# A change to a kernel

A Trainium2 kernel in raw Bass. Each change is traced through the code before it is run; then its result is given, and at the end why.

## The inputs

From the reference program:

~~~python
D_MODEL = 1024
BATCH = 1
SEQ = 512
DEPTH = 1
D_MIX = D_MODEL
RWKV_WIDTH = D_MIX // 2
RWKV_HEAD_DIM = 64
RWKV_HEADS = RWKV_WIDTH // RWKV_HEAD_DIM
DECAY_LORA = 64
ICLR_LORA = 64
GATE_LORA = 128
GLA_V_WIDTH = D_MIX - RWKV_WIDTH
GLA_HEADS = 4
GLA_DV = GLA_V_WIDTH // GLA_HEADS
GLA_DK = GLA_DV // 2
GLA_K_WIDTH = GLA_HEADS * GLA_DK
GLA_GATE_LORA = 16
GLA_TAU = 16.0
GLA_CHUNK = 16
N_GROUPS = 4
EXPERTS_PER_GROUP = 8
N_EXPERTS = N_GROUPS * EXPERTS_PER_GROUP
TOP_K = 2
D_EXPERT = 512
MOE_BLOCK = 128
RMS_EPS = 1e-6
RWKV_GN_EPS = 64e-5
RWKV_SPLITS = (RWKV_WIDTH, RWKV_WIDTH, RWKV_WIDTH, DECAY_LORA, DECAY_LORA, ICLR_LORA, ICLR_LORA, GATE_LORA)
GLA_SPLITS = (GLA_K_WIDTH, GLA_K_WIDTH, GLA_V_WIDTH, GLA_GATE_LORA, GLA_GATE_LORA, GLA_V_WIDTH)
RWKV_COLS = sum(RWKV_SPLITS)
D_IN_PROJ = RWKV_COLS + sum(GLA_SPLITS)
DEPTH_2 = 2
GRID_W = 64
CTX_LEN = 256
N_EVEN = (DEPTH_2 + 1) // 2
N_ODD = DEPTH_2 // 2
RNN_WIDTH = D_MODEL // 2
LRU_HEADS = 8
LRU_C = 8.0
def setup_inputs(seed=0):
    out = dict(first_inputs(seed))
    for name, value in second_inputs(seed + 1).items():
        if name != "x":
            out[name + "_2"] = value
    return out
def setup_inputs(seed=0):
    import zlib
    import numpy as np
    out = dict(_drawn_inputs(seed))
    spreads = {}
    factors = {'rw_a0_f': 2.746,
     'rw_a0_b': 2.721,
     'rw_ln_b': 4.363,
     'moe_b_coarse': 6.249,
     'moe_b_fine': 4.809,
     'conv_a_b_2': 3.578,
     'lru_br_2': 64.0,
     'lru_bi_2': 40.948,
     'conv_b_b_2': 8.0,
     'filt_freq_2': 2.812,
     'cf_b1_2': 8.0,
     'cf_dw_b_2': 8.0,
     'cf_ln_g_2': 2.759,
     'cf_ln_b_2': 32.71,
     'cf_b2_2': 24.053,
     'rw_w2_f': 3.108,
     'rw_w2_b': 2.674,
     'norm2_g_2': 2.678}
    for name, (base, spread) in spreads.items():
        noise = np.random.default_rng([zlib.crc32(name.encode()), seed]).standard_normal(out[name].shape)
        drawn = base * np.exp(spread * noise) if base else spread * noise
        out[name] = jnp.asarray(drawn.astype(out[name].dtype))
    for name, factor in factors.items():
        out[name] = (out[name] * factor).astype(out[name].dtype)
    return out
~~~

## The kernel

This version passes the check below. Parts that the changes do not touch are left out, as marked.

~~~python
import math
from contextlib import ExitStack
import numpy as np
import concourse.bass as bass
from concourse import mybir
ALU = mybir.AluOpType
ACT = mybir.ActivationFunctionType
F32 = mybir.dt.float32
F32R = mybir.dt.float32r
I32 = mybir.dt.int32
U32 = mybir.dt.uint32
AX = mybir.AxisListType
P = 128
D = 1024
KD = D // P
T = 512
KT = T // P
RMS_EPS = 1e-6
# ... lines 19 to 33 left out
PAIRS = 2
# ... lines 35 to 47 left out
MOD_BUFS = 3
# ... lines 49 to 54 left out
SOURCE_AT, PARTS_AT = 39136, (55520, 71904)
SLOTS_AT = (88288, 104672, 121056, 137440, 153824)
RAW_AT, ROUTE_AT = 207072, 170208
EXTRA_AT = (192768, 223456)
FIRST_W_AT = (RAW_AT, SLOTS_AT[3], SLOTS_AT[4])
EVEN_W_AT = (RAW_AT, SLOTS_AT[1], SLOTS_AT[2])
GAIN_AT, FEW_AT = 223456, 227552
NORM_AT = {"parts": (121152, 170304), "w": (104768, 137536, 153920), "pad": 186688, "mod_w": 192896, "mod_silu": (205184,), "rows": 209280,
# ... lines 63 to 69 stand in the diff
OVER_AT = {"wg": 88288, "wu": 121152, "wd": 170304, "rest": SOURCE_AT}
class Signal:
    def __init__(self, sem):
        self.sem, self.n = sem, 0
    def up(self, by=1):
        self.n += by
        return self.sem, by
class Since:
    def __init__(self, counter, ahead=0):
        self.counter, self.base = counter, counter.n + ahead
    def up(self, by=1):
        return self.counter.up(by)
    def at(self, n):
        return self.counter.sem, self.base + n
class Columns:
    def __init__(self):
        self.start, self.parts, self.n = {}, [], 0
# ... lines 87 to 94 left out
        return np.ascontiguousarray(np.concatenate(self.parts, axis=1))
def pack_vectors(a):
    cols = Columns()
    def put(name, v, rows=P):
# ... lines 99 to 139 left out
    tok, to = row % RW_CHUNK, np.arange(RW_CHUNK)[None, :]
# ... lines 141 to 153 left out
def hyena_tables():
# ... lines 155 to 165 left out
    inverse = (np.concatenate([np.cos(angle).T, np.sin(angle).T], axis=0) / T).astype(np.float32)
    return {"hy_z": np.ascontiguousarray(z.T[:, token]), "hy_window": np.ascontiguousarray(window[token]), "hy_spectrum": spectrum, "hy_inverse": inverse}
def build(nc, A, out, vec_at, const_at):
    ctx = ExitStack()
    with ctx:
        def signal(name):
            return Signal(ctx.enter_context(nc.semaphore(name)))
        names = {}
        def sbuf(stack, name, shape, dt=F32):
            names[name] = names.get(name, 0) + 1
            if names[name] > 1:
                name = f"{name}_{names[name]}"
            return stack.enter_context(nc.sbuf_tensor("s_" + name, shape, dt))
        def place(name, at, shape, dt=F32):
            names[name] = names.get(name, 0) + 1
            return nc.alloc_sbuf_tensor_at(f"s_{name}_{names[name]}", shape, dt, offset=at)
        ps = ctx.enter_context(nc.psum_tensor("ps", [P, 8, 512], F32))
        xT = sbuf(ctx, "xT", [P, KD, T])
# ... lines 184 to 188 left out
        ident, ones, head_ones, before, spread = (table(n, P) for n in ("ident", "ones", "head_ones", "before", "spread"))
        slots, experts, overflows = table("slots", SLOTS), table("experts", N_EXP1), table("overflows", N_OVER)
        first4, first8 = table("first4", 4), table("first8", 8)
        def vcol(name, k, n=1):
            at = vec_at[name] + k
            return vec[:, at:at + n]
# ... lines 195 to 205 left out
        lo_done = signal("lo_done")
        stored = signal("stored")
        norm_squared = signal("norm_squared")
        norm_summed = signal("norm_summed")
        norm_sums_here = signal("norm_sums_here")
        norm_ms = signal("norm_ms")
        norm_root = signal("norm_root")
        norm_diag = signal("norm_diag")
        norm_spread = signal("norm_spread")
        norm_dst = signal("norm_dst")
        norm_hi = signal("norm_hi")
        norm_lo = signal("norm_lo")
        def vlink(ins):
            ins.then_inc(*dve_step.up())
            nc.vector.wait_ge(dve_step.sem, dve_step.n)
# ... lines 221 to 225 left out
        class SplitWeights:
            def __init__(self, st, units, at=None):
# ... lines 228 to 248 left out
            def load(self, eng, first, end=None):
                for i in range(first, len(self.units) if end is None else end):
                    self.load_unit(eng, i)
# ... lines 252 to 261 left out
            def split_lo(self, pool, first, end=None):
                for i in range(first, len(self.units) if end is None else end):
                    at = slice(0, self.cols[i])
                    pool.wait_ge(hi_done.sem, self.h0 + i + 1)
                    nc.gpsimd.tensor_tensor(self.lo[:, i % 2, :, at], self.raw[:, i % 2, :, at], self.hi[:, i % 2, :, at].bitcast(F32), ALU.subtract).then_inc(lo_done.sem, 1)
            def split_lo_unit(self, dve, i):
                if i >= len(self.units):
                    return
                at = slice(0, self.cols[i])
                dve.wait_ge(hi_done.sem, self.h0 + i + 1)
                nc.vector.tensor_tensor(self.lo[:, i % 2, :, at], self.raw[:, i % 2, :, at], self.hi[:, i % 2, :, at].bitcast(F32), ALU.subtract).then_inc(lo_done.sem, 1)
# ... lines 273 to 337 left out
        def finish_modulation(l):
            vlink(nc.vector.tensor_tensor(mods[l][:], mods[l][:], vcol("b_mod_2", MOD_COLS * l, MOD_COLS), ALU.add))
            for j, (norm, part) in enumerate((("norm1_g_2", 1), ("norm2_g_2", 4))):
                nc.vector.scalar_tensor_tensor(scaled[l][:, j, :], mods[l][:, 8 * part:8 * part + 8], 1.0, vcol(norm, 8 * l, 8), ALU.add, ALU.mult)
# ... lines 342 to 350 left out
        def square_weights(at, w_dram):
            w = w_dram.rearrange("(k p) n -> p k n", p=P)
            return SplitWeights(None, [[(0, w[:, :, c:c + UNIT_COLS])] for c in range(0, D, UNIT_COLS)], at)
# ... lines 354 to 407 left out
                    def _(pool):
                        nc.gpsimd.memset(pad[:], 0.0).then_inc(*pool_out.up())
# ... lines 410 to 571 left out
                def _(act):
                    for j, (src, dst, n) in enumerate(jobs):
                        if j % 2:
                            act.wait_ge(mm_done.sem, m0 + j + 1)
                            nc.scalar.activation(dst[:, n, :], ps[:, j % 8, 0:src.shape[1] * P], ACT.Copy).then_inc(*act_evac.up())
                @block.vector
                def _(dve):
                    for j, (src, dst, n) in enumerate(jobs):
                        if j % 2 == 0:
                            dve.wait_ge(mm_done.sem, m0 + j + 1)
                            nc.vector.tensor_copy(dst[:, n, :], ps[:, j % 8, 0:src.shape[1] * P]).then_inc(*dve_evac.up())
# ... lines 583 to 601 left out
                    def _(sp):
                        for to, name in ((w2[0:64, :], "rw_w2_f"), (w2[64:128, :], "rw_w2_b"), (a2[0:64, :], "rw_a2_f"), (a2[64:128, :], "rw_a2_b")):
                            sp.dma_start(to, A[name]).then_inc(*here.up(16))
                        sp.dma_start(g2[:], A["rw_g2"]).then_inc(*gate_here.up(16))
                        sp.wait_ge(*here.at(64))
                        sp.wait_ge(*gate_here.at(16))
# ... lines 608 to 727 left out
        def rwkv_scan(bufs, v_, y, masks, side):
            C, N_STEP, BLK, TOP = RW_CHUNK, T // RW_CHUNK, 2 * CT, RW_LEVELS - 1
# ... lines 730 to 738 left out
            def part(ap, l, which):
                return ap.rearrange("p h (m two b) -> p h m two b", two=2, b=2 ** l)[:, :, :, which, :]
# ... lines 741 to 777 left out
            with ExitStack() as st:
                pe_did, dve_did, act_did, pool_did = (signal("rw_" + n) for n in ("pe", "dve", "act", "pool"))
                later = Modulation(st, side, at=(SCAN_AT["mod_w"], SCAN_AT["mod_silu"]))
                with nc.Block() as block:
                    @block.sync
                    def _(sp):
                        later.load(sp)
# ... lines 785 to 892 left out
                                    pool.wait_ge(dve_did.sem, done_at[("S", j - 1, 0, 0)][1])
# ... lines 894 to 911 left out
                    def _(dve):
                        tt, sided = nc.vector.tensor_tensor, 0
                        dve.wait_ge(pool_did.sem, 1)
                        for i, job in enumerate(jobs):
# ... lines 916 to 919 left out
                            X, Z, N, RB, RK = (x[j % 2] for x in (X2, Z2, N2, RB2, RK2))
# ... lines 921 to 962 left out
                    def _(sp):
                        ahead.load(sp, 0, 2)
                    @block.gpsimd
                    def _(pool):
                        ahead.split_lo(pool, 0, 2)
                        ahead.early = True
# ... lines 969 to 986 left out
                    def _(act):
                        ahead.split_hi(act, 0)
                        ahead.split_hi(act, 1)
                        act.wait_ge(dve_out.sem, v0 + CT + 1)
                        nc.scalar.activation(sq[:, 0, :], sq[:, 0, :], ACT.Sqrt).then_inc(*act_out.up())
# ... lines 992 to 1011 left out
        def gla_mixer(q, k, v, sums, back, og, o, both):
            NT, C, N, HALF = 2, GLA_CHUNK, GLA_N, GLA_SUB
# ... lines 1014 to 1207 left out
        class Region:
            def __init__(self, at):
                self.at = at
            def take(self, name, shape, dt=F32):
                got = place(name, self.at, shape, dt)
                self.at += -(-4 * math.prod(shape[1:]) // 32) * 32
                return got
# ... lines 1215 to 1235 left out
        class Residual:
            BANKS, LOGITS, SUMS = 6, 6, 7
# ... lines 1238 to 1457 left out
                def _(sp):
                    R.sync_weights(sp, A["moe_w_route"], A["moe_b_route"], R.row_bias[0:1, :])
                    R.sync_ring(sp, load_ahead)
                @block.gpsimd
                def _(pool):
                    R.gpsimd(pool)
# ... lines 1464 to 1568 left out
                def _(sp):
                    R.sync_weights(sp, A["router_2"][l], A["router_2"][l].rearrange("(p k) e -> p k e", p=P), w_dealt[:])
                    R.sync_ring(sp, load_ahead, True)
                @block.gpsimd
                def _(pool):
                    R.gpsimd(pool)
# ... lines 1575 to 1591 left out
                def _(act):
                    R.scalar_tiles(act)
                    act.wait_ge(dve_out.sem, v0 + 1)
                    nc.scalar.activation(lg[:], lg[:], ACT.Exp).then_inc(*act_out.up())
                    R.scalar_rows(act, 0, 2 * KT)
# ... lines 1597 to 1623 left out
        moe_scattered = signal("moe_scattered")
        moe_added = signal("moe_added")
        moe_tail_in = [signal(f"moe_tail_in{j}") for j in range(4)]
        def experts_pass(tag, ring, h_hi, h_lo, rankm, wts, n_exp, w_gate, w_up, w_down, ff, out_gate, shift=None, extra=None):
# ... lines 1628 to 1635 left out
            LAST_OUT = (0, 1, 2, 3, 6, 7, 4, 5)
# ... lines 1637 to 1644 left out
            Q = n_groups * PAIRS
# ... lines 1646 to 1693 left out
            first = Since(moe_first)
            eaten = Since(moe_eaten)
            half_done = Since(moe_half_done)
            scattered, added = moe_scattered.n, moe_added.n
# ... lines 1698 to 1706 left out
            def load(sp, i, group):
                s = slot(i, group == 0)
                for unit, a, b in pieces(s):
                    sp.dma_start(unit, source(i, group * 2 * PAIRS)[:, a:b]).then_inc(extra_in.sem if s is None else unit_in[s].sem, 16)
            def load_quarter(sp, i, group, q):
                s = slot(i, group == 0)
                at = slice(q * 1024, (q + 1) * 1024)
                sp.dma_start(ring[s][:, at], source(i, group * 2 * PAIRS)[:, at]).then_inc(unit_in[s].sem, 16)
            def load_tail(sp, i, q):
                _, p, half, x = units[i]
                e = (n_groups - 1) * 2 * PAIRS + (2 * p + x)
                to = ring[slot(i, False)][:, q * 2048:(q + 1) * 2048].rearrange("p (j d) -> p j d", d=512)
# ... lines 1719 to 1725 stand in the diff
                XG = place(tag + "_XG", SOURCE_AT + 2 * one_hot_bytes, [P, KD, GS])
                GT = region.take(tag + "_GT", [P, T], F32R)
# ... lines 1728 to 1763 left out
                def gathered_by_dve(b, bank):
                    to, got = gathered(b, bank)
                    if shift is None:
                        return nc.vector.tensor_copy(to, got)
                    return nc.vector.tensor_tensor(to, got, shift(b * per_bank, per_bank).unsqueeze(2).to_broadcast([P, per_bank, GS]), ALU.add)
# ... lines 1769 to 1774 stand in the diff
                    else:
                        ins = nc.vector.scalar_tensor_tensor(xT[:, d, :], ps[:, bank, :], out_gate(d), xT[:, d, :], ALU.mult, ALU.add)
                    ins.then_inc(moe_added.sem, 1)
                with nc.Block() as block:
                    @block.sync
                    def _(sp):
# ... lines 1781 to 1793 left out
                        for part in range(len(in_quarters) // 2):
                            for k in range(k_per):
                                if k < k_per - 1:
                                    sp.wait_ge(*eaten.at(part * (k_per - 1) + k + 1))
                                else:
                                    sp.wait_ge(mm.sem, job_at[("gate", 0, part, halves - 1)])
# ... lines 1800 to 1803 left out
                                refill(j, g)
                        if scalar_also is not None:
# ... lines 1806 to 1811 stand in the diff
                            def after_adds(p, n):
                                pe.wait_ge(moe_added.sem, g * (PAIRS * KD) + (added + (p - 1) * KD + n))
# ... lines 1814 to 1863 left out
                            for p in range(PAIRS):
# ... lines 1865 to 1928 left out
                                if last_group and p == PAIRS - 1:
# ... lines 1930 to 1932 left out
                                    for half in range(2):
                                        for f in range(nj):
# ... lines 1935 to 1937 left out
                                            if half == 1 and f == nj // 2:
                                                after_act("hi", p, 0)
                                                after_dve("lo", p, 0)
                                                after_adds(p, KD)
                                                for d in range(4):
# ... lines 1943 to 1952 stand in the diff
                                        after_act("turned", p, part)
                                        for half in range(2):
# ... lines 1955 to 1966 left out
                    def _(act):
# ... lines 1968 to 1970 left out
                        def group(g, last_group):
                            def after_pe(*job):
                                act.wait_ge(mm.sem, g * NM + job_at[job])
                            for p in range(PAIRS):
# ... lines 1975 to 1977 left out
                                for fh in parts:
                                    after_pe("turn", p, fh)
                                    nc.scalar.activation(hidT[:, fh * 4:(fh + 1) * 4, :], ps[:, fh, :].rearrange("p (f s) -> p f s", f=4), ACT.Copy).then_inc(act_did.sem, 1)
                                if not (last_group and p == PAIRS - 1):
                                    after_pe("down", p, halves - 1)
# ... lines 1983 to 1988 stand in the diff
                                for b in range(0, n_gb, 2):
# ... lines 1990 to 1992 left out
                            group(g, False)
# ... lines 1994 to 1999 stand in the diff
                        for b in range(1, n_gb, 2):
                            dve.wait_ge(*first.at(b + 1))
# ... lines 2002 to 2004 left out
                        def group(g, first_group=False, last_group=False):
# ... lines 2006 to 2009 left out
                            def back(p, which):
                                for d in which:
                                    dve.wait_ge(moe_scattered.sem, g * (PAIRS * KD) + (scattered + (p - 1) * KD + d + 1))
                                    add_output(d, OUT + d % 4)
                            for p in range(PAIRS):
# ... lines 2015 to 2030 left out
                                if p == PAIRS - 1 and not last_group:
                                    one_hots(g * (2 * PAIRS) + 2 * PAIRS, lambda: dve.wait_ge(dve_did.sem, V0 + g * NV + dve_at[("onehot",)]))
                                for half in range(2):
# ... lines 2034 to 2039 stand in the diff
                                    gathered_by_dve(b, b).then_inc(dve_did.sem, 1)
                        group(0, first_group=True)
# ... lines 2042 to 2050 stand in the diff
        def overflow_pass(h_hi, h_lo, rankm, wts, over_one, over_first, over_int, vector_ahead):
            wg = A["moe_w_gate"].rearrange("e (p k) f -> e p k f", p=P)
            wu = A["moe_w_up"].rearrange("e (p k) f -> e p k f", p=P)
# ... lines 2054 to 2081 left out
                def _(pool):
                    nc.gpsimd.memset(hid[:], 0.0).then_inc(mm.sem, 1)
                    pool.wait_ge(mm.sem, 1)
                    nc.gpsimd.memset(G[:], 0.0).then_inc(dve_did.sem, 1)
# ... lines 2086 to 2138 left out
                                act.wait_ge(mm.sem, o * NP + p_at["gate"] + 1)
# ... lines 2140 to 2161 left out
                                done("shift", V.tensor_tensor(r_o[:], r_o[:], over_first[:, bass.ds(o, 1)].to_broadcast([P, KT]), ALU.subtract))
# ... lines 2163 to 2181 left out
        class EvenInputs:
            BANKS = (4, 0, 1, 2, 3, 7, 5, 6)
            SUMS, SPREAD, SPREAD_X = 7, 5, 6
            COLS = (4, 5, 6, 7, 0, 1, 2, 3) + tuple(range(8, 20))
            N_CT, HC = CTX // P, 4
            def __init__(self, at):
# ... lines 2188 to 2194 left out
            def scalar_ahead(self, act):
                squares = place("ctx_sq", self.at["dst"], [P, self.N_CT, D])
# ... lines 2197 to 2206 left out
            def run(self, gate, xa, hy, gates, rate, state, jobs):
# ... lines 2208 to 2210 left out
                square = place("even_sq", at["parts"][1], [P, KD, T])
# ... lines 2212 to 2242 left out
                tiles += [("gate", q, pair_, None) for q in range(2) for pair_ in range(CT)]
                tiles += [("x", u, half, self.COLS[2 * u + half]) for u in range(2, 10) for half in range(2)]
                nth = {t: i for i, t in enumerate(tiles)}
                convs = [i for i, t in enumerate(tiles) if t[0] != "gate" and t[3] >= 4]
# ... lines 2247 to 2261 left out
                    def _(sp):
                        M.load(sp)
# ... lines 2264 to 2521 left out
                def _(sp):
                    for dst, src in ((z[:], A["hy_z"]), (w1[:], A["filt_w1_2"]), (w2[:], A["filt_w2_2"])):
                        sp.dma_start(dst, src).then_inc(*hidden_in.up(16))
                    for dst, src in ((w3[:], A["filt_w3_2"]), (win[:], A["hy_window"].rearrange("(t p) c -> p t c", p=P)),
                                     (spec[:], A["hy_spectrum"].rearrange("(t p) f -> p t f", p=P))):
                        sp.dma_start(dst, src).then_inc(*tables_in.up(16))
# ... lines 2528 to 2669 left out
                    def _(sp):
                        if not ahead.loaded:
                            sp.dma_start(inv[:], A["hy_inverse"].rearrange("(f p) t -> p f t", p=P)).then_inc(inv_here.sem, 16)
                            ahead.load(sp, 0, 2)
                            ahead.loaded = True
# ... lines 2675 to 2749 left out
        class TokenFactors:
            def __init__(self, region, sums, turned, spread, ahead=0):
# ... lines 2752 to 2761 left out
            def tensor_sum(self, k, x):
                last = nc.tensor.matmul(self.sums, ones[:, 0:1], x, start=(k == 0), stop=(k == KD - 1))
                if k == KD - 1:
                    last.then_inc(*self.summed.up())
# ... lines 2766 to 2773 left out
            def scalar_row(self, act):
                act.wait_ge(*self.summed.at(1))
                nc.scalar.activation(self.row[:], self.sums, ACT.Copy).then_inc(*self.row_here.up())
            def scalar_root(self, act):
                act.wait_ge(*self.ms_done.at(1))
                nc.scalar.activation(self.root[:], self.ms[:], ACT.Sqrt).then_inc(*self.root_done.up())
            def vector_factors(self, dve):
                V = nc.vector
                dve.wait_ge(*self.summed.at(2))
                V.tensor_scalar(self.ms[:], self.turned, 1.0 / D, RMS_EPS, ALU.mult, ALU.add).then_inc(*self.ms_done.up())
# ... lines 2784 to 2800 stand in the diff
            def bank(m, half):
                return ps[:, 2 * (m % SETS) + half, :]
            with nc.Block() as block:
                @block.sync
                def _(sp):
                    W.load(sp, loaded)
                    W.all_split(sp)
                    ahead.load(sp, 0, 2)
# ... lines 2809 to 2814 stand in the diff
                        pe.wait_ge(mixed.sem, m + 1)
# ... lines 2816 to 2827 stand in the diff
                    for m in range(KD):
                        W.ready(pe, m)
                        if m >= SETS:
                            pe.wait_ge(gated.sem, m - SETS + 1)
                        if m == 0:
                            for last in W.product_pair([bank(0, 0), bank(0, 1)], 0, parts, slice(0, T), lambda k: pe.wait_ge(*in_lo.at(k + 1))):
                                last.then_inc(*mm_done.up())
                        else:
                            for half in range(2):
                                W.product(bank(m, half), m, half * P, parts, slice(0, T)).then_inc(*mm_done.up())
# ... lines 2838 to 2841 left out
                    for c in range(KD):
                        pe.wait_ge(ln_squared.sem, c + 1)
                        L.tensor_sum(c, u[:, c, :])
                    L.tensor_turn(pe)
# ... lines 2846 to 2855 stand in the diff
                        act.wait_ge(*in_dst.at(k + 1))
                        nc.scalar.activation(parts[0][:, k, :], u[:, k, :], ACT.Identity, bias=shift(k)).then_inc(*in_hi.up())
                    for m in range(KD):
# ... lines 2859 to 2861 left out
                        nc.scalar.activation(sig[:, m % 2, :], bank(m, 1), ACT.Sigmoid, bias=vcol("cf_b1_2", KD + m)).then_inc(*act_out.up())
# ... lines 2863 to 2865 left out
                    for c in range(KD):
                        act.wait_ge(centred.sem, c + 1)
                        nc.scalar.activation(u[:, c, :], acc[:, c, :], ACT.Square).then_inc(ln_squared.sem, 1)
# ... lines 2869 to 2874 left out
                def _(dve):
                    V = nc.vector
                    def tap(k, m):
                        return vcol("cf_dw_w_2", k * KD + m)
# ... lines 2879 to 2887 stand in the diff
                        if k < KD:
# ... lines 2889 to 2895 stand in the diff
                        W.split_lo_unit(dve, m + 2)
                        dve.wait_ge(gated.sem, m + 1)
                        vlink(V.tensor_scalar(acc[:, m, :], u[:, m, :], tap(mid, m), vcol("cf_dw_b_2", m), ALU.mult, ALU.add))
# ... lines 2899 to 2905 left out
                    dve.wait_ge(meaned.sem, 1)
                    for c in range(KD):
                        V.tensor_tensor(acc[:, c, :], acc[:, c, :], ps[:, MEAN, :], ALU.subtract).then_inc(centred.sem, 1)
                    ahead.split_lo_unit(dve, 0)
                    L.vector_factors(dve)
                    ahead.split_lo_unit(dve, 1)
                    ahead.early = True
# ... lines 2913 to 2964 stand in the diff
        mods = [sbuf(ctx, f"mod_l{l}", [P, 48]) for l in range(2)]
        mod_c = sbuf(ctx, "mod_ctx", [P, 24])
        scaled = [sbuf(ctx, f"scaled_l{l}", [P, 2, KD]) for l in range(2)]
        with ExitStack() as blk1:
# ... lines 2969 to 3012 left out
            with ExitStack() as moe:
                h_hi = sbuf(moe, "h_hi1", [P, KT, D], F32R)
                h_lo = sbuf(moe, "h_lo1", [P, KT, D], F32R)
                few = Region(GAIN_AT)
# ... lines 3017 to 3022 left out
                with ExitStack() as experts_part:
                    ring = ring_slots(FIRST_W_AT)
                    load_ahead, run = experts_pass("m1", ring, h_hi, h_lo, rankm, wts, N_EXP1, A["moe_w_gate"], A["moe_w_up"], A["moe_w_down"], 512, None)
# ... lines 3026 to 3029 left out
                    N = EvenInputs(NORM_AT)
                    run(region, lambda: count_overflows(region, cnt, over_one, over_first, over_int), N.load_ahead, N.scalar_ahead)
                overflow_pass(h_hi, h_lo, rankm, wts, over_one, over_first, over_int, N.vector_ahead)
        def part(l, j):
# ... lines 3034 to 3040 stand in the diff
                few = Region(FEW_AT)
                rankm = few.take("rankm_c", [P, KT, N_EXP2])
                wts = few.take("wts_c", [P, KT, N_EXP2])
                ring = ring_slots(EVEN_W_AT if l == 0 else FIRST_W_AT)
                load_ahead, run = experts_pass(f"c{l}", ring, h_hi, h_lo, rankm, wts, N_EXP2, A["exp_w1_2"][l], A["exp_w3_2"][l], A["exp_w2_2"][l], FF2, out_gate, shift, [place("extra_unit", at, [P, n]) for at, n in zip(EXTRA_AT, (3072, 1024))])
# ... lines 3046 to 3052 stand in the diff
            hy = sbuf(mixers, "hy", [P, 3 * CT, T])
            spec = sbuf(mixers, "spec", [P, KT, T])
            Kc = place("Kc", EVEN_AT["Kc"], [P, KT, HYENA_ORDER, HYENA_WIDTH])
# ... lines 3056 to 3065 left out
            W = square_weights(EVEN_W_AT, A["w_out_2"])
            for o in range(HYENA_ORDER):
                to = cat[:, CT:2 * CT, :] if o == HYENA_ORDER - 1 else hy[:, 0:CT, :]
# ... lines 3069 to 3075 stand in the diff
            at = vec_at["final_g_2_row"]
# ... lines 3077 to 3088 stand in the diff
    gw2 = np.zeros((32, 2, 256), np.float32)
    gw2[0:16, 0], gw2[16:32, 1] = a["gla_gw2_f"][0], a["gla_gw2_b"][0]
# ... lines 3091 to 3112 left out
def kernel(**inputs):
# ... lines 3114 to 3117 left out
    A = {name: nc.dram_tensor(f"in_{name}", v.shape, mybir.dt.from_np(v.dtype), kind="ExternalInput").ap() for name, v in ins.items()}
# ... lines 3119 to 3122 left out
~~~

## The check

Each version is built for the chip and then run in the instruction-level simulator with its race detector on. The run must end, and the outputs must be finite and agree with the reference within bounds. A version can fail by a data race, a semaphore race, a deadlock, NaN or inf, wrong values, a read of memory that it has not written, or a refusal by the build. The simulator fills memory that was never written with NaN and refuses most reads of bytes that still belong to an earlier tile.

## Change 1, to the kernel above

~~~diff
--- before.py
+++ after.py
@@ -63,7 +63,7 @@
            "diag": 217472, "few": 226752, "two": 222592, "ctx_parts": (55520, 63712), "xc": 71904, "hc": 76000, "dst": 47328, "spread": 76000,
            "r": 47328, "i": 80096, "th": 209280, "h": 217472}
 CF_EARLY = 1
-CONF_AT = {"parts": (71904, 88288), "w": (198880, 170304, 104672), "sig": 121056, "inverse": 125152, "factors": 125664}
+CONF_AT = {"u": PARTS_AT[0], "parts": (71904, 88288), "w": (198880, 170304, 104672), "sig": 121056, "inverse": 125152, "factors": 125664, "last_factors": 129824}
 SCAN_AT = {"mod_w": 215904, "mod_silu": (90720, 84576)}
 EVEN_AT = {"r": 104768, "i": 121152, "th": 137536, "h": 153920, "Kc": 170304, "Ks": 186688, "filters": 203072,
            "both": 47328, "sum1": 88288, "diff1": 96576, "conv": 88288, "inv": 96480, "even": 224000}
@@ -1719,7 +1719,7 @@
                 sp.dma_start(to, wd[e, :, q * 4:(q + 1) * 4, half * 512:(half + 1) * 512]).then_inc(*tail_in[2 * half + q].up(16))
             def load_ahead(sp, i):
                 load(sp, i, 0)
-            def run(region, aside=None, load_also=None, scalar_also=None):
+            def run(region, aside=None, load_also=None, scalar_also=None, closing=None):
                 one_hot_bytes = 4 * KT * GS
                 G = place(tag + "_G", SOURCE_AT, [P, KT, GS], F32R)
                 Gw = place(tag + "_Gw", SOURCE_AT + one_hot_bytes, [P, KT, GS])
@@ -1769,6 +1769,8 @@
                 def scatter(d, bank):
                     nc.tensor.matmul(ps[:, bank, :], Y_hi[:, d * P:(d + 1) * P], GT[:], start=True, stop=False)
                     nc.tensor.matmul(ps[:, bank, :], Y_lo[:, d * P:(d + 1) * P], GT[:], start=False, stop=True).then_inc(moe_scattered.sem, 1)
+                def last_added(d):
+                    return moe_added.sem, added + (Q - 1) * KD + d + 1
                 def add_output(d, bank):
                     if out_gate is None:
                         ins = nc.vector.tensor_tensor(xT[:, d, :], ps[:, bank, :], xT[:, d, :], ALU.add)
@@ -1806,6 +1808,8 @@
                             sp.wait_ge(mm.sem, (n_groups - 1) * NM + job_at[("up", PAIRS - 1, halves - 1, halves - 1)])
                         if load_also is not None:
                             load_also(sp)
+                        if closing is not None:
+                            closing.sync(sp)
                     @block.tensor
                     def _(pe):
                         def group(g, first_group=False, last_group=False):
@@ -1943,10 +1947,14 @@
                                                     scatter(d, LAST_OUT[d])
                                             last = down(w, f, f * 512 if halves == 2 else f * D + half * 512, half)
                                         last.then_inc(*half_done.up())
+                                    if closing is not None:
+                                        closing.tensor_first(pe, last_added)
                                     after_act("hi", p, 1)
                                     after_dve("lo", p, 1)
                                     for d in range(4, KD):
                                         scatter(d, LAST_OUT[d])
+                                    if closing is not None:
+                                        closing.tensor_last(pe, last_added)
                                 else:
                                     for part in parts:
                                         w = [unit("down", p, part, x) for x in range(2)]
@@ -1983,6 +1991,8 @@
                                 act.wait_ge(dve_did.sem, V0 + g * NV + dve_at[("slot_weight", p)])
                                 for half in range(2):
                                     if last_group and p == PAIRS - 1:
+                                        if half == 1 and closing is not None:
+                                            closing.scalar_first(act, last_added)
                                         act.wait_ge(*half_done.at(half + 1))
                                     nc.scalar.activation(Y_hi[:, half * 512:(half + 1) * 512], ps[:, DOWN + half, :], ACT.Copy, scale=w_slot[:]).then_inc(act_did.sem, 1)
                             if not last_group:
@@ -1994,6 +2004,8 @@
                         group(n_groups - 1, True)
                         if scalar_also is not None:
                             scalar_also(act)
+                        if closing is not None:
+                            closing.scalar_last(act, last_added)
                     @block.vector
                     def _(dve):
                         one_hots(0, lambda: dve.wait_ge(dve_did.sem, 1))
@@ -2034,6 +2046,10 @@
                                     after_act("hi", p, half)
                                     at = slice(half * 512, (half + 1) * 512)
                                     nc.vector.scalar_tensor_tensor(Y_lo[:, at], ps[:, DOWN + half, :], w_slot[:], Y_hi[:, at].bitcast(F32), ALU.mult, ALU.subtract).then_inc(dve_did.sem, 1)
+                                    if last_group and p == PAIRS - 1:
+                                        for d in range(4 * half, 4 * half + 4):
+                                            dve.wait_ge(moe_scattered.sem, scattered + (Q - 1) * KD + d + 1)
+                                            add_output(d, LAST_OUT[d])
                             if not last_group:
                                 for b in range(1, n_gb, 2):
                                     after_pe("gather", b)
@@ -2042,9 +2058,8 @@
                         with dve.Fori(1, n_groups - 1) as g:
                             group(g)
                         group(n_groups - 1, last_group=True)
-                        for d in range(KD):
-                            dve.wait_ge(moe_scattered.sem, scattered + (Q - 1) * KD + d + 1)
-                            add_output(d, LAST_OUT[d])
+                        if closing is not None:
+                            closing.vector(dve, last_added)
                 moe_scattered.n += Q * KD
                 moe_added.n += Q * KD
             return load_ahead, run
@@ -2784,17 +2799,38 @@
                 dve.wait_ge(*self.root_done.at(1))
                 vlink(V.reciprocal(self.rstd[:], self.root[:]))
                 V.tensor_tensor(self.diag[:], bcast(ident, KT), self.rstd[:].unsqueeze(2).to_broadcast([P, KT, P]), ALU.mult).then_inc(*self.diag_done.up())
-        def conformer(W, u, acc, at, shift, ahead, loaded):
+        class ConformerSquares:
+            def __init__(self, u, F):
+                self.u, self.F = u, F
+                self.squared = Since(norm_squared)
+            def sync(self, sp):
+                return
+            def squares(self, act, added, which):
+                for d in which:
+                    act.wait_ge(*added(d))
+                    nc.scalar.activation(self.u[:, d, :], xT[:, d, :], ACT.Square).then_inc(*self.squared.up())
+            def scalar_first(self, act, added):
+                self.squares(act, added, range(4))
+            def scalar_last(self, act, added):
+                self.squares(act, added, range(4, KD))
+            def sums(self, pe, which):
+                for d in which:
+                    pe.wait_ge(*self.squared.at(d + 1))
+                    self.F.tensor_sum(d, self.u[:, d, :])
+            def tensor_first(self, pe, added):
+                self.sums(pe, range(4))
+            def tensor_last(self, pe, added):
+                self.sums(pe, range(4, KD))
+            def vector(self, dve, added):
+                return
+        def conformer(W, u, acc, at, shift, ahead, loaded, F, L):
             rows = T // GRID_W
             mid = (CONF_TAPS - 1) // 2
             MEAN, SETS = 6, 3
             parts = [place("cf_part", a, [P, KD, T], F32R) for a in at["parts"]]
             sig = place("cf_sig", at["sig"], [P, 2, T])
             inverse = place("cf_inverse", at["inverse"], [P, P])
-            region = Region(at["factors"])
-            F = TokenFactors(region, 7, 6, 5)
-            L = TokenFactors(region, 7, 0, 1, 1)
-            squared, in_dst, in_hi, in_lo = (Since(norm_squared), signal("cf_squared_odd")), Since(norm_dst), Since(norm_hi), Since(norm_lo)
+            in_dst, in_hi, in_lo = Since(norm_dst), Since(norm_hi), Since(norm_lo)
             gated, mixed, meaned, centred, ln_squared, ln_scaled = (signal("cf_" + n) for n in ("gated", "mixed", "meaned", "centred", "squared", "scaled"))
             m0, a0, p0 = mm_done.n, act_out.n, pool_out.n
             W.unit_end = [m0 + 2 * (m + 1) for m in range(KD)]
@@ -2809,6 +2845,7 @@
                 @block.gpsimd
                 def _(pool):
                     nc.gpsimd.memset(inverse[:], 1.0 / D).then_inc(*pool_out.up())
+                    W.split_lo(pool, 0, 2)
                 @block.tensor
                 def _(pe):
                     def mean_of(m):
@@ -2816,12 +2853,6 @@
                         last = nc.tensor.matmul(ps[:, MEAN, :], inverse[:], acc[:, m, :], start=(m == 0), stop=(m == KD - 1))
                         if m == KD - 1:
                             last.then_inc(meaned.sem, 1)
-                    for k in range(KD):
-                        if k % 2 == 0:
-                            pe.wait_ge(*squared[0].at(k // 2 + 1))
-                        else:
-                            pe.wait_ge(squared[1].sem, k // 2 + 1)
-                        F.tensor_sum(k, u[:, k, :])
                     F.tensor_turn(pe)
                     F.tensor_spread(pe)
                     pe.wait_ge(pool_out.sem, p0 + 1)
@@ -2846,10 +2877,8 @@
                     L.tensor_spread(pe)
                 @block.scalar
                 def _(act):
-                    for k in range(1, KD, 2):
-                        nc.scalar.activation(u[:, k, :], xT[:, k, :], ACT.Square).then_inc(*squared[1].up())
+                    F.scalar_row(act)
                     W.split_hi(act, 0)
-                    F.scalar_row(act)
                     F.scalar_root(act)
                     W.split_hi(act, 1)
                     for k in range(KD):
@@ -2879,9 +2908,6 @@
                     def low(k):
                         dve.wait_ge(*in_hi.at(k + 1))
                         V.scalar_tensor_tensor(parts[1][:, k, :], u[:, k, :], shift(k), parts[0][:, k, :].bitcast(F32), ALU.add, ALU.subtract).then_inc(*in_lo.up())
-                    for k in range(0, KD, 2):
-                        V.tensor_tensor(u[:, k, :], xT[:, k, :], xT[:, k, :], ALU.mult).then_inc(*squared[0].up())
-                    W.split_lo_unit(dve, 0)
                     F.vector_factors(dve)
                     dve.wait_ge(*F.spread_done.at(1))
                     for k in range(KD + 1):
@@ -2889,7 +2915,7 @@
                             V.scalar_tensor_tensor(u[:, k, :], xT[:, k, :], scaled[1][:, 0, k:k + 1], F.spread, ALU.mult, ALU.mult).then_inc(*in_dst.up())
                         if k > 0:
                             low(k - 1)
-                    W.split_lo_unit(dve, 1)
+                    dve.wait_ge(lo_done.sem, W.l0 + 2)
                     for m in range(KD):
                         dve.wait_ge(act_out.sem, a0 + m + 1)
                         V.scalar_tensor_tensor(u[:, m, :], bank(m, 0), vcol("cf_b1_2", m), sig[:, m % 2, :], ALU.add, ALU.mult).then_inc(gated.sem, 1)
@@ -2913,52 +2939,78 @@
                     dve.wait_ge(*L.spread_done.at(1))
                     for c in range(KD):
                         V.scalar_tensor_tensor(acc[:, c, :], acc[:, c, :], vcol("cf_ln_g_2", c), L.spread, ALU.mult, ALU.mult).then_inc(ln_scaled.sem, 1)
-        def norm_and_store(gain, gain_here):
-            with ExitStack() as st:
-                rows = sbuf(st, "out_rows", [P, KT, D])
-                square = sbuf(st, "out_square", [P, 2, 512])
-                part = sbuf(st, "out_part", [P, KT, 2])
-                ms = sbuf(st, "out_ms", [P, KT])
-                root = sbuf(st, "out_root", [P, KT])
-                rstd = sbuf(st, "out_rstd", [P, KT])
-                turned, summed, meaned, rooted, scaled_rows = signal("out_turned"), signal("out_summed"), signal("out_meaned"), signal("out_rooted"), signal("out_scaled")
+        class LastNorm:
+            BANKS = ((0, 1, 2, 3), (6, 7, 4, 5))
+            def __init__(self, gain, gain_here):
+                self.gain, self.gain_here = gain, gain_here
+                few = Region(PARTS_AT[1])
+                self.rows = place("out_rows", PARTS_AT[0], [P, KT, D])
+                self.square = few.take("out_square", [P, KT, 512])
+                self.part = few.take("out_part", [P, KT, 2])
+                self.ms, self.root, self.rstd, self.spare = (few.take("out_" + n, [P, KT]) for n in ("ms", "root", "rstd", "spare"))
+                self.turned, self.summed, self.meaned, self.rooted = (Since(x) for x in (norm_squared, norm_summed, norm_ms, norm_root))
+                self.gained, self.rstd_here, self.first_half, self.second_half = (Since(x) for x in (norm_dst, norm_diag, norm_hi, norm_lo))
+            def sync(self, sp):
                 s0 = stored.n
-                with nc.Block() as block:
-                    @block.sync
-                    def _(sp):
-                        for t in range(KT):
-                            sp.wait_ge(scaled_rows.sem, 2 * t + 2)
-                            sp.dma_start(out[t * P:(t + 1) * P, :], rows[:, t, :]).then_inc(*stored.up(16))
-                        sp.wait_ge(stored.sem, s0 + 16 * KT)
-                    @block.tensor
-                    def _(pe):
-                        for t in range(KT):
-                            for half in range(2):
-                                for c in range(4):
-                                    last = nc.tensor.transpose(ps[:, 2 * t + half, c * P:(c + 1) * P], xT[:, half * 4 + c, t * P:(t + 1) * P], ident)
-                                last.then_inc(turned.sem, 1)
-                    @block.scalar
-                    def _(act):
-                        for t in range(KT):
-                            for half in range(2):
-                                act.wait_ge(turned.sem, 2 * t + half + 1)
-                                nc.scalar.activation(square[:, half, :], ps[:, 2 * t + half, :], ACT.Square, accum_out=part[:, t, half:half + 1]).then_inc(summed.sem, 1)
-                            act.wait_ge(meaned.sem, t + 1)
-                            nc.scalar.activation(root[:, t:t + 1], ms[:, t:t + 1], ACT.Sqrt).then_inc(rooted.sem, 1)
-                    @block.vector
-                    def _(dve):
-                        V = nc.vector
-                        dve.wait_ge(gain_here.sem, 16)
-                        for t in range(KT):
-                            at = slice(t, t + 1)
-                            dve.wait_ge(summed.sem, 2 * t + 2)
-                            vlink(V.tensor_tensor(ms[:, at], part[:, t, 0:1], part[:, t, 1:2], ALU.add))
-                            V.tensor_scalar(ms[:, at], ms[:, at], 1.0 / D, RMS_EPS, ALU.mult, ALU.add).then_inc(meaned.sem, 1)
-                            dve.wait_ge(rooted.sem, t + 1)
-                            vlink(V.reciprocal(rstd[:, at], root[:, at]))
-                            for half in range(2):
-                                to = slice(half * 512, (half + 1) * 512)
-                                V.scalar_tensor_tensor(rows[:, t, to], ps[:, 2 * t + half, :], rstd[:, at], gain[:, to], ALU.mult, ALU.mult).then_inc(scaled_rows.sem, 1)
+                for t in range(KT):
+                    sp.wait_ge(*self.first_half.at(t + 1))
+                    sp.wait_ge(*self.second_half.at(t + 1))
+                    sp.dma_start(out[t * P:(t + 1) * P, :], self.rows[:, t, :]).then_inc(*stored.up(16))
+                sp.wait_ge(stored.sem, s0 + 16 * KT)
+            def turn(self, half, t):
+                for c in range(4):
+                    last = nc.tensor.transpose(ps[:, self.BANKS[half][t], c * P:(c + 1) * P], xT[:, half * 4 + c, t * P:(t + 1) * P], ident)
+                last.then_inc(*self.turned.up())
+            def tensor_first(self, pe, added):
+                pe.wait_ge(*added(3))
+                for t in range(2):
+                    self.turn(0, t)
+            def tensor_last(self, pe, added):
+                for t in range(2, KT):
+                    self.turn(0, t)
+                pe.wait_ge(*added(KD - 1))
+                for t in range(KT):
+                    self.turn(1, t)
+            def scalar_first(self, act, added):
+                nc.scalar.activation(self.spare[:], ident[:, 0:KT], ACT.Sqrt)
+            def squares(self, act, half, t):
+                act.wait_ge(*self.turned.at(half * KT + t + 1))
+                to = self.rows[:, t, 512:] if half else self.square[:, t, :]
+                nc.scalar.activation(to, ps[:, self.BANKS[half][t], :], ACT.Square, accum_out=self.part[:, t, half:half + 1]).then_inc(*self.summed.up())
+            def scalar_last(self, act, added):
+                def scale(t):
+                    at = slice(t, t + 1)
+                    act.wait_ge(*self.meaned.at(t + 1))
+                    nc.scalar.activation(self.root[:, at], self.ms[:, at], ACT.Sqrt).then_inc(*self.rooted.up())
+                def first(t):
+                    act.wait_ge(*self.rstd_here.at(t + 1))
+                    nc.scalar.activation(self.rows[:, t, 0:512], self.rows[:, t, 0:512], ACT.Copy, scale=self.rstd[:, t:t + 1]).then_inc(*self.first_half.up())
+                for t in range(KT):
+                    self.squares(act, 0, t)
+                act.wait_ge(*self.gained.at(KT))
+                self.squares(act, 1, 0)
+                for t in range(1, KT + 1):
+                    if t < KT:
+                        self.squares(act, 1, t)
+                    scale(t - 1)
+                    if t > 1:
+                        first(t - 2)
+                first(KT - 1)
+            def vector(self, dve, added):
+                V = nc.vector
+                dve.wait_ge(self.gain_here.sem, 16)
+                for t in range(KT):
+                    dve.wait_ge(*self.turned.at(t + 1))
+                    V.tensor_tensor(self.rows[:, t, 0:512], ps[:, self.BANKS[0][t], :], self.gain[:, 0:512], ALU.mult).then_inc(*self.gained.up())
+                for t in range(KT):
+                    at = slice(t, t + 1)
+                    dve.wait_ge(*self.summed.at(KT + t + 1))
+                    vlink(V.tensor_tensor(self.ms[:, at], self.part[:, t, 0:1], self.part[:, t, 1:2], ALU.add))
+                    V.tensor_scalar(self.ms[:, at], self.ms[:, at], 1.0 / D, RMS_EPS, ALU.mult, ALU.add).then_inc(*self.meaned.up())
+                    dve.wait_ge(*self.rooted.at(t + 1))
+                    V.reciprocal(self.rstd[:, at], self.root[:, at]).then_inc(*self.rstd_here.up())
+                    dve.wait_ge(*self.rstd_here.at(t + 1))
+                    V.scalar_tensor_tensor(self.rows[:, t, 512:], ps[:, self.BANKS[1][t], :], self.rstd[:, at], self.gain[:, 512:], ALU.mult, ALU.mult).then_inc(*self.second_half.up())
         def ring_slots(W_at):
             free = [at for at in SLOTS_AT if at not in W_at]
             return [place("ring", at, [P, 4096]) for at in free + list(W_at)]
@@ -3034,7 +3086,7 @@
             return lambda k, n=1: mods[l][:, 8 * j + k:8 * j + k + n]
         def weight(l, j):
             return lambda k: scaled[l][:, j, k:k + 1]
-        def moe_choice(l, W, src, norm, shift, out_gate, gate, bias=None, load_also=None):
+        def moe_choice(l, W, src, norm, shift, out_gate, gate, bias=None, load_also=None, closing=None):
             with ExitStack() as moe:
                 h_hi = sbuf(moe, "h_hi_c", [P, KT, D], F32R)
                 h_lo = sbuf(moe, "h_lo_c", [P, KT, D], F32R)
@@ -3046,7 +3098,7 @@
                 region = Region(ROUTE_AT)
                 R = Residual(f"c{l}", region, W, src, h_hi, h_lo, norm, N_EXP2, gate, bias, side=[(1, m, 0) for m in range(MOD_EVEN, MOD_COLS)] if l == 0 else None)
                 residual_route_choice(l, R, region, shift, rankm, wts, load_ahead)
-                run(Region(ROUTE_AT), (lambda: finish_modulation(1)) if l == 0 else None, load_also)
+                run(Region(ROUTE_AT), (lambda: finish_modulation(1)) if l == 0 else None, load_also, None, closing)
         with ExitStack() as even:
             cat = sbuf(even, "cat", [P, 2 * CT, T])
             mixers = even.enter_context(ExitStack())
@@ -3069,7 +3121,10 @@
                 hyena_conv(o, hy[:, 0:CT, :], to, hy[:, CT:3 * CT, :], spec, inv, inv_here, Kc, Ks, W, EVEN_AT)
             mixers.close()
             W_in = conformer_weights(CONF_AT["w"])
-            moe_choice(0, W, cat, weight(0, 1), part(0, 3), part(0, 5), part(0, 2), None, lambda sp: W_in.load(sp, 0, CF_EARLY))
+            u = place("cf_u", CONF_AT["u"], [P, KD, T])
+            F = TokenFactors(Region(CONF_AT["factors"]), 0, 6, 5)
+            L = TokenFactors(Region(CONF_AT["last_factors"]), 7, 0, 1, 1)
+            moe_choice(0, W, cat, weight(0, 1), part(0, 3), part(0, 5), part(0, 2), None, lambda sp: W_in.load(sp, 0, CF_EARLY), ConformerSquares(u, F))
         final_gain = place("final_gain", GAIN_AT, [P, D])
         final_gain_here = signal("final_gain_here")
         def load_final_gain(sp):
@@ -3077,12 +3132,9 @@
             sp.dma_start(final_gain[:], A["vectors"][:, at:at + D]).then_inc(final_gain_here.sem, 16)
         with ExitStack() as conf:
             hT = sbuf(conf, "hT_l1", [P, KD, T])
-            with ExitStack() as convolution:
-                u = sbuf(convolution, "cf_u", [P, KD, T])
-                W = square_weights(FIRST_W_AT, A["cf_w2_2"])
-                conformer(W_in, u, hT, CONF_AT, part(1, 0), W, CF_EARLY)
-            moe_choice(1, W, hT, weight(1, 1), part(1, 3), part(1, 5), part(1, 2), vcol("cf_b2_2", 0, KD), load_final_gain)
-        norm_and_store(final_gain, final_gain_here)
+            W = square_weights(FIRST_W_AT, A["cf_w2_2"])
+            conformer(W_in, u, hT, CONF_AT, part(1, 0), W, CF_EARLY, F, L)
+            moe_choice(1, W, hT, weight(1, 1), part(1, 3), part(1, 5), part(1, 2), vcol("cf_b2_2", 0, KD), load_final_gain, LastNorm(final_gain, final_gain_here))
 def layout(inputs):
     a = {k: np.ascontiguousarray(np.asarray(v)) for k, v in inputs.items()}
     vectors, consts = pack_vectors(a), shape_constants()
~~~

### Trace

1. The hunks, in order.
 - `CONF_AT` gains `u` at 55520 and `last_factors` at 129824.
 - `run` gains `closing`; `last_added(d)` names `moe_added` at `added + (Q-1)*KD + d + 1`.
 - Closing hooks go in on sync, tensor (before and after the last scatters 4..7), scalar (before `half_done` for half 1, and after the last group) and vector (end).
 - The vector's last adds move into the `half` loop of the last pair.
 - `ConformerSquares` is new. `conformer` loses its own squares and sums, takes `F, L`, and gives `split_lo` of units 0 and 1 to Pool.
 - `norm_and_store` becomes `LastNorm`, with placed buffers and `Since` counters.
 - The call sites build `u`, `F`, `L` before `moe_choice(0)`, and `LastNorm` before `moe_choice(1)`.

2. Addresses of `u`. [P, 8, 512] fp32 is 16384 bytes, so 55520..71904. In `PARTS_AT = (55520, 71904)` that is the first parts buffer. `SOURCE_AT` is 39136, and G and Gw take 2 * 4*KT*GS from there, with XG [P, 8, GS] after them. With GS = 256: G 4096, Gw 4096, XG at 47328 with 8192, ending at 55520. That is 39136+8192+8192 = 55520 exactly. So it ends no later than 55520. So u is clear of G, Gw and XG. The residual's parts at 55520 and 71904 would be read by its products in an earlier block, before `experts_pass`'s block. Does h_hi or h_lo lie there? Those come from `sbuf(moe, ...)`, a stack whose top is unprinted.

3. The stack allocator against `place`. Previously `u` came from `sbuf(convolution, ...)` on the stack beside `hT`. Now u is placed at 55520. In `moe_choice(0)` the live stack holds `cat` [P, 8, 512] 16384 bytes, h_hi and h_lo. If the fixed part ends near 6368, then 16384 for cat would reach 22752, and h_hi 16384 would reach 39136 = `SOURCE_AT`. That fits h_hi and h_lo with cat overlapping nothing only if the base is -10016, so the real heights are not derivable here: three 16384 buffers are 49152 and exceed 39136. h_hi is [P, KT, D] = 4*1024*4 = 16384, h_lo likewise, and cat [P, 2*CT, T], with CT = RWKV_WIDTH/128 = 4, is 16384 more. xT adds 16384. That total of 65536 is above 39136, so the stack cannot sit wholly below `SOURCE_AT`.

4. Where is it then? `RAW_AT` 207072 and `GAIN_AT` 223456 are high. If the stack ran up from 0, xT, tables, cat, h_hi and h_lo would pass 55520, and `SOURCE_AT` may be the source's own place: `SOURCE_AT` 39136 + 16384 = 55520. So cat occupies 39136..55520, the "source" of the residual. Then h_hi and h_lo come after cat on the stack: 55520..71904 and 71904..88288, which are exactly `PARTS_AT`, and `SLOTS_AT[0]` = 88288 begins after. Hence the three constants are the stack positions of cat, h_hi and h_lo. Is that sound? The name `PARTS_AT` suits split hi/lo parts, and the residual's source (cat) is dead in the experts block, which is why G and XG may sit at `SOURCE_AT`. This reading makes step 2's XG bound sit inside cat's 16384 bytes.

5. So does u at 55520 fall on h_hi? In `experts_pass` h_hi and h_lo feed the gather products, which form XG from tokens. Squares 0..3 are written by `scalar_first` in the last group, last pair, before ACT's wait for `half_done` of half 1. The last gather was done before that: the last group gathers nothing more (`if not last_group: for b in range(...)`), and `one_hots` for a next group is skipped. The added wait `act.wait_ge(*added(d))` requires the add of pair Q-1, which requires its scatter, which follows all gathers of that group on the PE queue. MATMULs complete in program order by the Trainium skill's TensorE page, so h_hi's reads are finished and ordered through `moe_scattered` and `moe_added`. The data order holds.

6. Allocation bookkeeping. `alloc_sbuf_tensor_at` takes an explicit offset, and passing code already overlays it on stack tensors (G over cat). However, the simulator "refuses most reads of bytes that still belong to an earlier tile". Does u read its own writes? ACT writes all of `u[:, d, :]` and PE's `tensor_sum` reads it after `squared.at(d+1)`. After the write the bytes are u's. Later `conformer` writes u by DVE from xT with `in_dst`, then reads. Fine.

7. In `conformer` hT is the stack's next after cat is closed, so 39136..55520, and u at 55520 does not meet it. Parts (71904, 88288) are clear: u ends at 71904. W units: FIRST 198880, 170304, 104672. sig is 121056..125152, inverse 125152 + 512 = 125664, factors 125664..129824 (4160 bytes). `last_factors` begins at 129824, and the same size ends at 133984, below `SLOTS_AT[3]` = 137440. The factor class holds row, ms, root, rstd, diag (512 columns, 2048 bytes) and others left out; formerly F and L sat in the same region one after the other, so L started where F ended. If F is 4160 or less, no overlap. Row as [1, 512] is 2048, diag 2048, ms, root and rstd at 32 bytes each (16 padded to 32): 4096 + 96 = 4192 exceeds 4160 by 32. With ms and root only that would be 4160. The class has `self.row`, `self.ms`, `self.root`, `self.rstd`, `self.diag` printed: row 2048 + diag 2048 + 3*32 = 4192 if row is a full [1, 512].

8. Does that 32-byte overlap matter? The order of `take` is in left-out lines, as is row's shape. L's first item would be written at the earliest in `L.scalar_row`, after F's use (`F.spread` is read through F's whole input scaling in PSUM, not SBUF). F's buffers are dead by then, since L's sums follow acc, which follow F.spread. So even an overlap would be ordered in time and no F value is read after L writes. This closes by `dve.wait_ge(*F.spread_done.at(1))`.

9. Do F's bytes at 125664 collide with the experts pass of layer 0? Ring slot `SLOTS_AT[2]` = 121056..137440 is a ring slot, and with `EVEN_W_AT` the ring is free + W. F in the pass itself only accumulates to PSUM (`tensor_sum`); `scalar_row` is in `conformer`, a later block. No SBUF write by F in the pass.

10. PSUM for F: `self.sums` was bank 7, now bank 0. `tensor_first` runs sums d = 0..3 into bank 0 after `closing.tensor_first` is placed, before the scatters 4..7 into banks 6, 7, 4, 5. Is bank 0 free? Scatter d = 0 used bank 0 (`LAST_OUT[0]` = 0); its add is done since squares 0..3 wait `added(d)`, and the PE waits `squared.at(1)`. So bank 0 was read before the sum's start. From k = 0 start=True and k = 7 stop; in between only banks 4..7 are written by scatters, so no other `first_mm` clears bank 0.

11. Deadlock check on ConformerSquares. PE issues scatters 0..3 inside half 1, then down of half 1, `half_done`, then waits for squares 0..3. ACT order: Y_hi half 0, then `scalar_first` (waits added 0..3), then half 1's `half_done`. DVE order: half 0 waits Y_hi half 0, Y_lo half 0, then scatters 0..3, adds 0..3. PE's scatters 0..3 wait `after_act("hi", p, 0)`, `after_dve("lo", p, 0)`, `after_adds(p, KD)`. That last is pair p's earlier output count: `added + (p-1)*KD + KD` plus g's offset = p*KD, the adds of pair p-1, done by `back` earlier on DVE. No cycle. Then ACT's Y_hi half 1 → DVE Y_lo half 1 → scatters 4..7 → adds 4..7 → `scalar_last` squares → PE `tensor_last`. Clean. DVE adds at d = 4..7 in half 1 come after the Y_lo half 1 on the same engine.

12. DVE counts: `dve_did` is not touched by adds; the adds increment `moe_added`. `last_added(d)`: previous adds total (Q-1)*KD, plus d+1. Correct.

13. `Since` bases. `ConformerSquares` is built before `moe_choice(0)`, whose Residual runs in between. `self.squared = Since(norm_squared)` takes `counter.n` at construction, when does the constructor run? It is an argument to `moe_choice`, evaluated before the Residual's program adds to `norm_squared`. Does the Residual use `norm_squared`? `TokenFactors.summed` and the Residual's own norm are in left-out lines. F likewise: `self.summed = Since(...)` at construction, before the Residual; L has `ahead=1`, written so that L's base skips F's increments. If the Residual used `norm_summed` through `up`, F's `at(1)` would name a value met during the residual.

14. Test that. The Residual takes a `norm` weight, has `SUMS = 7` and `scalar_rows(act, 0, 2 * KT)`, which suggests row-wise statistics of its own. The signals `norm_squared` to `norm_lo` serve norm blocks: EvenInputs with SUMS and SPREAD, the first block and the conformer. `LastNorm` is also built before `moe_choice(1)`, with eight of these signals. A residual that stepped any of them would make a base taken from it before the residual stale. The residual's body is left out, so the printed lines do not show a use. Its printed handshakes use `dve_out` and `act_out`.

15. LastNorm's `Since` uses: turned 8, summed 8, meaned 4, rooted 4, gained 4, rstd_here 4, first_half 4, second_half 4. Each has a single incrementing engine. After `conformer`, L and F have used `norm_summed` and others with their Python counts rising before construction, so the base is right. F's and L's names of `summed` count `summed.at(2)` for the turn, with `ahead` for L of 1; that code was passing, and F's and L's construction order is unchanged.

16. LastNorm places. rows at 55520..71904 on h_hi, few at 71904 on h_lo: square 8192, part 32, and four 32-byte items. `scalar_first` writes `spare` at about 80224..80256 in the h_lo bytes, without any `added` wait: `nc.scalar.activation(self.spare[:], ident[:, 0:KT], ACT.Sqrt)`. Is h_lo's last gather done? ACT has passed Y_hi half 0 of the last pair, waiting `half_done.at(1)`, a matmul increment on PE after every gather. Ordered.

17. PSUM banks. `BANKS[0] = (0,1,2,3)`: `tensor_first` waits `added(3)`, then turns t = 0, 1 into banks 0, 1, whose scatters 0, 1 are read out. Bank 2 and 3 in `tensor_last`, after added(3) also. `BANKS[1] = (6,7,4,5)` wait added(7). The down banks DOWN+half are read by ACT and DVE for Y; scatters to 4..7 in turn already had to await those, and added(7) comes after. Transposes of xT chunk `half*4+c`: half 0 needs xT 0..3, done. Good.

18. ACT squares half 0 read bank t while DVE's gain product reads the same bank t. Both wait only for `turned.at(t+1)`. ACT: `ps[:, BANKS[0][t], :]` after `turned.at(t+1)`. DVE: `V.tensor_tensor(rows, ps[:, BANKS[0][t], :], gain)` after `turned.at(t+1)`. Nothing orders the two; both reads touch the same bank on all quadrants. The Trainium skill's PSUM page says ScalarE-read with VectorE-read on one bank × quadrant at the same time raises `PSUM_COLLISION` and mostly returns wrong data. In the old version `summed` → `meaned` → `rooted` ordered ACT's square before DVE's product. For half 1, DVE waits `summed.at(KT+t+1)` first, so only half 0 lacks the order.

19. Can they overlap in time? turned 1 and 2 come from `tensor_first`, before PE waits for Y_hi half 1. ACT then does Y_hi half 1 and waits in `scalar_last`; DVE first does Y_lo half 1 and adds 4..7, each awaiting scatters, before `closing.vector`. ACT reaches `squares(0, 0)` right after Y_hi half 1, so ACT is ahead by Y_lo and four adds. For t = 0, 1 it is likely done before. For t = 2, 3 the turns follow the scatters 4..7; PE turns take about 4 transposes each, while DVE's four adds of 512 from PSUM take roughly 0.65 µs each, so ACT at about 0.6 µs per square likely finishes t = 3 by DVE's first product or near it. On the expected timing banks differ, but no semaphore closes the pair. Whether the race detector counts two unordered reads of one bank is a question the code does not settle; a happens-before check over bank conflicts would report it, one over writes would not.

20. Other new operands. ACT Copy with `scale=self.rstd[:, t:t+1]` matches the use `scale=w_slot[:]`. In-place rows 0:512 by ACT waits `gained.at(KT)` before and `rstd_here`. Half 1 squares write `rows[:, t, 512:]` as scratch, then DVE overwrites after `summed`. `part` 0 and 1 are both summed by `KT+t+1`, ACT in order. `rooted`, `rstd_here` chain: ACT `scale(t-1)` waits meaned, DVE waits rooted; no cycle, since squares t precede scale(t-1). Final loads of gain come from `load_also` before `closing.sync` on SP. GAIN_AT 223456..227552 ends at `FEW_AT`, clear of rankm.

21. Pool `split_lo(pool, 0, 2)` waits `hi_done`; the DVE's `W.split_lo_unit(dve, m+2)` increments `lo_done` after `wait_ge(lo_done.sem, W.l0 + 2)`, so two incrementers are ordered. Pool tensor_tensor is in SBUF only. ACT's `split_hi` 0 now follows `F.scalar_row`, which awaits PE's sum from the previous block; no cycle.

22. Weighing. Addresses, counts and waits close, with the unprinted Residual body the one unseen dependence of the `Since` bases. The riskiest new access is step 18: ACT and DVE read banks 0 to 3 with no ordering, which only a timing margin separates. Against that, the margin is several adds, and two reads do not conflict as data. The forecast is a pass, with a PSUM bank conflict as the chief alternative.

Verdict before the run: it passes the check (chance of passing: 60 in 100).

### Result

The version failed with a data race.

~~~text
PsumBankConflict: PSUM bank conflict (core 0): DVE READ(ps) and the earlier Activation READ(ps) both use PSUM bank 0, partitions 0-31, and nothing orders them: the earlier instruction is Activation instruction #790 and engine DVE is only synchronized with Activation instructions through #789.
Prior Instruction I-17866 : ACT Activation wait:S[norm_squared]>=15 out=[dt.float32@s_out_square_1_15698_set:[[2048, 128], [1, 512]], dt.float32@s_out_part_1_15699_set:[[8, 128], [1, 1]]] in=[dt.float32@ps_set:[[4096, 128], [1, 512]], 0, 1, 0] func=ActivationFunctionType.Square  update:S[norm_summed]++1
Current Instruction I-18228 : DVE TensorTensor wait:S[norm_squared]>=15 out=[dt.float32@s_out_rows_1_15697_set:[[4096, 128], [1, 512]]] in=[dt.float32@ps_set:[[4096, 128], [1, 512]], dt.float32@s_final_gain_1_14750_set:[[1024, 128], [1, 512]]] op=AluOpType.mult  update:S[norm_dst]++1
~~~

## Trying a fix

Step 18: the DVE product I-18228 and the ACT square I-17866 both read bank 0 after `norm_squared` >= 15 only. The DVE wait must be on `summed`, as for half 1. Each half 0 square steps it, so `summed.at(t + 1)` names square t and implies its turn.

~~~diff
--- before.py
+++ after.py
@@ -3001,5 +3001,5 @@
                 dve.wait_ge(self.gain_here.sem, 16)
                 for t in range(KT):
-                    dve.wait_ge(*self.turned.at(t + 1))
+                    dve.wait_ge(*self.summed.at(t + 1))
                     V.tensor_tensor(self.rows[:, t, 0:512], ps[:, self.BANKS[0][t], :], self.gain[:, 0:512], ALU.mult).then_inc(*self.gained.up())
                 for t in range(KT):
~~~

ACT issues squares 0 to 3 of half 0 before it waits for `gained.at(KT)`, so the new wait closes no cycle. Counts 1 to 4 of `summed` are half 0 and 5 to 8 are half 1, as the later waits assume. The turns stay ordered through ACT. The risk left is a fault in the rest of LastNorm that this one hid, such as its placed buffers or stores; the printed waits there look closed. Chance of passing: 88 in 100.

The patched version passed the check.

The run confirms that ordering each half 0 product behind its square cures the conflict, and that nothing it hid fails the check; the patched version was not run on a chip. Between product t and square t it gives up no overlap that the chip allows, since two engines may not read one bank and partition group at the same time. "The DVE wait must be on `summed`" is too strong: squares that waited for `gained.at(t + 1)` would also order each pair. Half 1 needs no mend.

## Why change 1 failed

Two engines on one PSUM bank and partition group must be ordered, two reads included; the PSUM page of the Trainium skill says so. The old `norm_and_store` had `dve.wait_ge(summed.sem, 2 * t + 2)` ahead of every product, so both squares of the tile were done first. The page says that overlapping reads raise `PSUM_COLLISION` and mostly return wrong data. Whether these would overlap on a chip is not run.

The trace in hindsight. Step 18 found the very pair, and quoted the page against it; steps 19 and 22 let it go. Step 19 replaced a missing semaphore with an estimate that ACT stays ahead by the Y_lo write and four adds, and doubted that a checker counts reads. Step 22 then said "two reads do not conflict as data".

The page cited in step 18 contradicts step 22 directly. Time is no order either: step 19 called t = 0 and 1 likely done before, and the message names bank 0.

The printed code was enough: for half 0 both engines wait for the same count of `turned`, while for half 1 the DVE has `self.summed.at(KT + t + 1)`. The forecast should have been a failure by an unordered PSUM bank access.

Steps 3 and 4 inferred the stack addresses without a printed line to fix them, so steps 5, 6, 7 and 16 lean on a guess for where cat, h_hi, h_lo and hT lie. Step 22's "Addresses, counts and waits close" therefore claims more than the printed lines show. Step 7 also gives the wrong name to 198880, 170304 and 104672: they are `CONF_AT["w"]`, not `FIRST_W_AT`.

To carry over. When two different engines among TensorE, ScalarE and VectorE access one PSUM bank and partition group, reads against reads included, look for a chain of semaphore waits from one access to the other. A shared wait on the producer, or an estimated lead in time, does not order them.
